# A change to a kernel

A Trainium2 kernel in Tile. Each change is traced through the code before it is run; then its result is given, and at the end why.

## The inputs

From the reference program:

~~~python
D_MODEL = 1024
BATCH = 1
SEQ = 256
DEPTH = 2
CTX_LEN = 256
GRID_W = 64
HEAD_DIM = 64
NA_HEADS = 6
NA_WIN_H = 8
NA_WIN_W = 16
NA_QBLK_W = 16
NA_KBLK_W = NA_QBLK_W + NA_WIN_W
SW_HEADS = 6
SW_KV_HEADS = 2
SW_WINDOW = 128
SW_BLOCK = 128
CONV_DIM = 256
CONV_WIDTH = 31
D_FF = 2816
ROPE_BASE = 10000.0
EPS = 1e-6
NEG_INF = -1e30
N_BRANCH = 3
N_MOD = 9
A_DIM = NA_HEADS * HEAD_DIM
B_Q_DIM = SW_HEADS * HEAD_DIM
B_KV_DIM = SW_KV_HEADS * HEAD_DIM
IN_DIM = 3 * A_DIM + B_Q_DIM + 2 * B_KV_DIM + 2 * CONV_DIM + N_BRANCH * D_MODEL
SPLIT_POINTS = (A_DIM, 2 * A_DIM, 3 * A_DIM, 3 * A_DIM + B_Q_DIM,
                3 * A_DIM + B_Q_DIM + B_KV_DIM, 3 * A_DIM + B_Q_DIM + 2 * B_KV_DIM,
                3 * A_DIM + B_Q_DIM + 2 * B_KV_DIM + 2 * CONV_DIM)
kernel_name = 'hybrid_natten_swa_conformer_prefix_dit_block'
_drawn_inputs = setup_inputs
def setup_inputs(seed: int = 0) -> dict:
    key = jax.random.key(seed)
    ks = jax.random.split(key, 32)
    f32 = jnp.float32
    D = D_MODEL
    nrm = lambda k, shape, fan_in: jax.random.normal(k, shape, f32) * fan_in ** -0.5
    small = lambda k, shape, s: jax.random.normal(k, shape, f32) * s
    return {
        'x': jax.random.normal(ks[0], (BATCH, SEQ, D), f32),
        'c': jax.random.normal(ks[1], (BATCH, D), f32),
        'ctx': jax.random.normal(ks[2], (BATCH, CTX_LEN, D), f32),
        'c_ctx': jax.random.normal(ks[3], (D,), f32),
        'w_ada': nrm(ks[4], (DEPTH, D, N_MOD * D), D),
        'b_ada': small(ks[5], (DEPTH, N_MOD * D), 0.02),
        'norm_g': 1.0 + small(ks[6], (DEPTH, 3, D), 0.05),
        'w_ffn1_gu': nrm(ks[7], (DEPTH, D, 2 * D_FF), D),
        'w_ffn1_down': nrm(ks[8], (DEPTH, D_FF, D), D_FF),
        'w_ffn2_gu': nrm(ks[9], (DEPTH, D, 2 * D_FF), D),
        'w_ffn2_down': nrm(ks[10], (DEPTH, D_FF, D), D_FF),
        'w_in': nrm(ks[11], (DEPTH, D, IN_DIM), D),
        'b_gate': small(ks[12], (DEPTH, N_BRANCH * D), 0.02),
        'na_rpb': small(ks[13], (DEPTH, NA_HEADS, 2 * NA_WIN_H - 1, 2 * NA_WIN_W - 1), 0.1),
        'sw_sink': small(ks[14], (DEPTH, SW_HEADS), 0.5),
        'conv_dw_w': nrm(ks[15], (DEPTH, CONV_WIDTH, CONV_DIM), CONV_WIDTH),
        'conv_dw_b': small(ks[16], (DEPTH, CONV_DIM), 0.02),
        'conv_ln_g': 1.0 + small(ks[17], (DEPTH, CONV_DIM), 0.05),
        'conv_ln_b': small(ks[18], (DEPTH, CONV_DIM), 0.02),
        'w_out_a': nrm(ks[19], (DEPTH, A_DIM, D), A_DIM),
        'w_out_b': nrm(ks[20], (DEPTH, B_Q_DIM, D), B_Q_DIM),
        'w_out_c': nrm(ks[21], (DEPTH, CONV_DIM, D), CONV_DIM),
        'w_out': nrm(ks[22], (DEPTH, D, D), D),
        'final_g': 1.0 + small(ks[23], (D,), 0.05),
    }
def setup_inputs(seed=0):
    import zlib
    import numpy as np
    out = dict(_drawn_inputs(seed))
    spreads = {}
    factors = {'b_gate': 8.0,
     'na_rpb': 8.0,
     'sw_sink': 8.0,
     'conv_dw_b': 7.482,
     'conv_ln_g': 3.814,
     'conv_ln_b': 8.0}
    for name, (base, spread) in spreads.items():
        noise = np.random.default_rng([zlib.crc32(name.encode()), seed]).standard_normal(out[name].shape)
        drawn = base * np.exp(spread * noise) if base else spread * noise
        out[name] = __import__('jax').numpy.asarray(drawn.astype(out[name].dtype))
    for name, factor in factors.items():
        out[name] = (out[name] * factor).astype(out[name].dtype)
    return out
~~~

## The kernel

This version passes the check below. Parts that the changes do not touch are left out, as marked.

~~~python
from collections import deque
from contextlib import ExitStack
from itertools import cycle
import numpy as np
import concourse.bass as bass
import concourse.tile as tile
from concourse import mybir
from concourse._compat import with_exitstack
F32 = mybir.dt.float32
F32R = mybir.dt.float32r
AF = mybir.ActivationFunctionType
ALU = mybir.AluOpType
AX = mybir.AxisListType
P = 128
D = 1024
KD = 8
NX = 256
NT = 512
DEPTH = 2
DFF = 2816
KF = 22
GRID_W = 64
WIN_W = 16
HD = 64
CONV_W = 31
CPAD = CONV_W // 2
EPS = 1e-6
NEG = -1e30
NMOD = 9
MT = NMOD * KD
QSCALE = HD ** -0.5
QA, KA, VA, QB, KB, VB, U, GT = 0, 384, 768, 1152, 1536, 1664, 1792, 2304
QB_ORDER = (0, 3, 1, 4, 2, 5)
V_C = 0
V_BADA = V_C + 2 * KD
V_NG = V_BADA + DEPTH * MT
V_FG = V_NG + DEPTH * 3 * KD
V_BG = V_FG + KD
V_CW = V_BG + DEPTH * 24
V_CB = V_CW + DEPTH * 2 * CONV_W
V_LG = V_CB + DEPTH * 2
V_LB = V_LG + DEPTH * 2
V_SK = V_LB + DEPTH * 2
# ... lines 44 to 52 stand in the diff
WB, WS = 8, 4
W_AHEAD = 3
N_AFTER = 300
N_EARLY = 2
N_WT = DEPTH * (2 * (2 * KF * KD + KD * KF) + 42 * KD + KD * (3 + 3 + 2) + KD * KD)
ADA_W = (KF - 2) * 2 * KD + 6 * KF
# ... lines 59 to 78 stand in the diff
    nc = tc.nc
    cpool = ctx.enter_context(tc.tile_pool(name="cpool", bufs=1))
    rawp = ctx.enter_context(tc.tile_pool(name="rawp", bufs=N_RAWP))
    whp = ctx.enter_context(tc.tile_pool(name="whp", bufs=N_WHP))
    wlp = ctx.enter_context(tc.tile_pool(name="wlp", bufs=N_WLP))
    slots = ctx.enter_context(tc.tile_pool(name="slots", bufs=N_SLOTS))
    small = ctx.enter_context(tc.tile_pool(name="small", bufs=8))
    psum = ctx.enter_context(tc.tile_pool(name="psum", bufs=8, space=bass.MemoryType.PSUM))
    plan = []
    uid = [0]
    def nm(s):
        uid[0] += 1
        return f"{s}_{uid[0]}"
    def S(dt=F32, name="s"):
        return slots.tile([P, 2 * NQ], dt, tag="s", name=nm(name))
    def S2(name):
        return S(F32R, name + "h"), S(F32R, name + "l")
    def ring(n, dt, name):
        return cycle([S(dt, name) for _ in range(n)])
    def PS(name="ps"):
        return psum.tile([P, NT], F32, tag="ps", name=nm(name))
    def f32(ap):
        return ap.bitcast(F32)
    def split(hi, lo, src):
        nc.scalar.activation(out=hi, in_=src, func=AF.Copy)
        nc.vector.tensor_tensor(out=lo, in0=src, in1=f32(hi), op=ALU.subtract)
    hx, hc = slice(0, NX), slice(NX, NT)
    half = (hx, hc)
    vt = cpool.tile([P, V_N], F32, name="vt")
# ... lines 108 to 111 left out
    ident = cpool.tile([P, P], F32, name="ident")
# ... lines 113 to 131 left out
        return cpool.tile([P, PH_N], F32, tag="phase", name=nm("phase"))
    mod, modA, modG = [], [], []
    for l in range(DEPTH):
        mod.append(cpool.tile([P, MT, 2], F32, name=f"mod{l}"))
        modA.append(cpool.tile([P, 3, KD, 2], F32, name=f"modA{l}"))
        modG.append(cpool.tile([P, 3, KD, 2], F32, name=f"modG{l}"))
# ... lines 138 to 160 left out
    def ada_first(ch, raws):
        for h in range(2):
# ... lines 163 to 174 left out
            pt = PS("adat")
# ... lines 176 to 185 left out
    class Ada:
        def __init__(self):
            self.n = 0
            self.rows = None
# ... lines 190 to 194 left out
        def run(self, n):
            for _ in range(n):
                l, t = divmod(self.n + 16, MT)
                if t % KD == 0:
                    self.acc = small.tile([P, KD, 2, 2], F32, tag="macc", name=nm("macc"), bufs=2)
                raw = rawp.tile([P, D], F32, tag="raw", name=nm("araw"))
                nc.sync.dma_start(raw, adaT[self.n])
                for s in range(2):
                    for h in range(2):
                        c = slice(h * NT, (h + 1) * NT)
                        nc.vector.tensor_tensor_reduce(
                            out=junk, in0=raw[:, c], in1=self.rows[:, s, c], scale=1.0, scalar=0.0,
                            op0=ALU.mult, op1=ALU.add, accum_out=self.acc[:, t % KD, s, h:h + 1],
                        )
                self.n += 1
                if t % KD == KD - 1:
                    c = slice(t + 1 - KD, t + 1)
                    m = mod[l][:, c, :]
                    nc.vector.tensor_tensor(out=m, in0=self.acc[..., 0], in1=self.acc[..., 1], op=ALU.add)
                    o = V_BADA + l * MT
                    nc.vector.tensor_tensor(
                        out=m, in0=m, in1=vt[:, o + c.start:o + c.stop].unsqueeze(2).to_broadcast([P, KD, 2]),
                        op=ALU.add,
                    )
                    mod_chunk(l, t // KD)
    ada = Ada()
    class Stream:
        def __init__(self):
            self.pos = 0
            self.made = 0
            self.ahead = 0
            self.blks = deque()
            self.raws = deque()
            self.loaded = 0
        def load(self):
            raw = rawp.tile([P, WB * P], F32, tag="raw", name=nm("raw"))
# ... lines 231 to 233 left out
        def make(self):
# ... lines 235 to 239 left out
            hi = whp.tile([P, WS * P], F32R, tag="wh", name=nm("wh"))
            lo = wlp.tile([P, WS * P], F32R, tag="wl", name=nm("wl"))
# ... lines 242 to 257 left out
        def wide(self, name, l, r, cs):
            o = (self.pos % WS) * P
            for c in cs:
                self.one(name, l, r, c)
            n = len(cs)
            return self.blks[0][0][:, o:o + n * P], self.blks[0][1][:, o:o + n * P]
    W = Stream()
    def mm3(ps, w, x, start, stop):
        (wh, wl), (xh, xl) = w, x
        nc.tensor.matmul(ps, wh, xh, start=start, stop=False)
        nc.tensor.matmul(ps, wh, xl, start=False, stop=False)
        nc.tensor.matmul(ps, wl, xh, start=False, stop=stop)
# ... lines 270 to 275 left out
        for _ in steps(*a):
            pass
    def inv_root(groups, nt, unit):
        pt = PS("sums")
# ... lines 280 to 302 left out
    class Norm:
        def __init__(self, l, br, sets):
            self.l, self.br, self.sets = l, br, sets
            self.nq = NX * len(sets)
            self.n_first = N_FIRST[len(sets)]
            self.Q = [None] * KD
            self.sq = None
            self.rs = None
            self.H = None
        def square(self, k, eng=None):
            full = slice(0, self.nq)
# ... lines 314 to 322 left out
        def scale(self, k):
            l, br, n = self.l, self.br, len(self.sets)
            qh, ql = S2("q")
            for s in self.sets:
                A = modA[l][:, br, k, s:s + 1]
# ... lines 328 to 341 left out
        def first(self, fns, n):
            wts = [f() for f in fns[:n]]
            pss = [[PS("f") for _ in self.sets] for _ in wts]
# ... lines 345 to 370 left out
        def parts(self, p):
            out = []
            t = S(name="fs")
            for s in self.sets:
                b = small.tile([P, 1], F32, tag="fb", name=nm("fb"), bufs=16)
                nc.vector.tensor_copy(b, p[s][:, NX:NX + 1])
                sl = half[s]
# ... lines 378 to 380 left out
        def hidden(self, ks):
            l, br = self.l, self.br
            full = slice(0, self.nq)
            for k in ks:
                h, lo = S2("H")
                t = S(name="nt")
                self.H.append((h, lo))
                if k >= KD - N_POOL:
                    nc.gpsimd.tensor_tensor(out=t[:, full], in0=R[k][:, full], in1=self.rs[:, full], op=ALU.mult)
                    for s in self.sets:
                        nc.scalar.activation(
                            out=t[:, half[s]], in_=t[:, half[s]], func=AF.Identity,
                            bias=shift(l, br, k, s), scale=modA[l][:, br, k, s:s + 1],
# ... lines 394 to 396 left out
                for s in self.sets:
                    sl = half[s]
# ... lines 399 to 402 left out
                for s in self.sets:
                    sl, B = half[s], shift(l, br, k, s)
# ... lines 405 to 418 left out
    class FirstNorm(Norm):
        def scale(self, k):
            qh, ql = S2("q")
            for s in self.sets:
                A, sl = modA[0][:, 0, k, s:s + 1], half[s]
# ... lines 424 to 432 left out
        def done(self):
            in_order(self.begin, self.end, N_AFTER)
        def blocks(self, fns):
            wts, pss, gens, res = [], [], [], []
# ... lines 437 to 529 left out
    def ffn(l, br, norm, nxt, ada_end=None):
        name = "w_ffn1" if br == 0 else "w_ffn2"
        sets = norm.sets
        full = slice(0, NX * len(sets))
# ... lines 534 to 546 left out
        for i in range(KF):
# ... lines 548 to 554 left out
            if len(a) < len(b):
                ps, sl, _ = a[0]
                a = [(ps[:, half[s]], half[s], None) for s in sets]
            if len(b) < len(a):
                ps, sl, _ = b[0]
                b = [(ps[:, half[s]], half[s], None) for s in sets]
            for pa, pb in zip(a, b):
                sl = pa[1]
                if pa[2] is None:
                    nc.scalar.activation(out=g[:, sl], in_=pa[0], func=AF.Silu)
                else:
                    t, _, bias = pa
# ... lines 567 to 569 left out
                else:
                    t, _, bias = pb
                    nc.vector.scalar_tensor_tensor(
                        out=g[:, sl], in0=t, scalar=bias, in1=g[:, sl], op0=ALU.add, op1=ALU.mult)
            split(gh[:, full], gl[:, full], g[:, full])
            G.append((gh, gl))
            ada.run(bg(i))
        if isinstance(norm, FirstNorm):
            norm.done()
        project(l, br, name + "_down", G, sets, nxt, lambda f: bg(KF + f))
    def middle(l, norm, nxt):
        last = l == DEPTH - 1
        full = slice(0, NT)
        qs = hx if last else full
        nst = 1 if last else 2
        sets = [0] if last else [0, 1]
        nu = 2 if last else 3
        def pair(name):
            if not last:
                return S2(name)
            t = S(F32R, name)
            return t[:, hx], t[:, hc]
        ph = phase()
# ... lines 593 to 600 stand in the diff
            return W.col("w_in", l, c)
        cols = [KA + j * P for j in range(3)] + [U + 256, U]
        fb = norm.first([lambda c=c: w_in(c) for c in cols], 3)
# ... lines 604 to 618 stand in the diff
            nc.vector.tensor_scalar(out=b, in0=b, scalar1=0.5, scalar2=None, op0=ALU.mult)
            nc.scalar.activation(out=sg[:, sl], in_=t, func=AF.Tanh, bias=b, scale=0.5)
            nc.gpsimd.tensor_scalar(
                out=sg[:, sl], in0=sg[:, sl], scalar1=1.0, scalar2=1.0, op0=ALU.mult, op1=ALU.add)
            t, sl, b = pu
            nc.vector.scalar_tensor_tensor(
                out=hp[:, 0, s, CPAD:CPAD + NX], in0=t, scalar=b, in1=sg[:, sl], op0=ALU.add, op1=ALU.mult)
        H = norm.H
        def block(c, sl):
            ps = PS("b")
            for _ in steps(ps, w_in(c), H, sl):
                yield
            return ps
        def now(gen):
            while True:
                try:
                    next(gen)
                except StopIteration as e:
                    return e.value
        pg = now(block(U + 256 + P, qs))
        sg = S(name="sg")
        nc.scalar.activation(out=sg[:, qs], in_=pg[:, qs], func=AF.Tanh, scale=0.5)
        pu = now(block(U + P, qs))
        nc.vector.scalar_tensor_tensor(
            out=hp[:, 1, :nst, CPAD:CPAD + NX],
            in0=sg[:, qs].rearrange("p (s t) -> p s t", t=NX), scalar=1.0,
            in1=pu[:, qs].rearrange("p (s t) -> p s t", t=NX), op0=ALU.add, op1=ALU.mult,
        )
        due = []
        def after(n, fn):
            due.append([n * (2 if last else 1), fn])
        def tick(n=1):
            for d in due:
                d[0] -= n
            while due and due[0][0] <= 0:
                due.pop(0)[1]()
        def flush():
            while due:
                due.pop(0)[1]()
        yc = []
        def conv():
            accs = [S(name="cacc") for _ in range(2)]
            cw = small.tile([P, 2 * CONV_W], F32, tag="cw", name=nm("cw"), bufs=1)
# ... lines 662 to 697 stand in the diff
                return next(taps)
            def mean():
                pm = PS("cmean")
                for c in range(2):
                    nc.tensor.matmul(pm[:, qs], onesC, accs[c][:, qs], start=c == 0, stop=c == 1)
                for c in range(2):
                    nc.vector.tensor_tensor(out=accs[c][:, qs], in0=accs[c][:, qs], in1=pm[:, qs], op=ALU.subtract)
                    q = new("csq")
                    nc.scalar.activation(out=q[:, qs], in_=accs[c][:, qs], func=AF.Square)
                    sq.append(q)
                after(8, sums)
            def sums():
                gen.append(inv_rms(sq, qs.stop, onesC[:, 0:1], res, new))
                next(gen[0])
                after(8, rest)
            def rest():
                next(gen[0], None)
                for c in range(2):
                    t = accs[c]
                    og, ob = V_LG + l * 2 + c, V_LB + l * 2 + c
# ... lines 718 to 721 left out
                    nc.gpsimd.tensor_scalar(
                        out=t[:, qs], in0=t[:, qs], scalar1=1.0, scalar2=vt[:, ob:ob + 1], op0=ALU.mult, op1=ALU.add)
                    g = new("cg")
                    nc.scalar.activation(out=g[:, qs], in_=t[:, qs], func=AF.Tanh, scale=0.5)
                    nc.vector.scalar_tensor_tensor(
                        out=t[:, qs], in0=g[:, qs], scalar=1.0, in1=t[:, qs], op0=ALU.add, op1=ALU.mult)
                    h, lo = pair("yc")
                    nc.scalar.activation(out=h[:, qs], in_=t[:, qs], func=AF.Copy, scale=0.5)
                    nc.vector.scalar_tensor_tensor(
                        out=lo[:, qs], in0=t[:, qs], scalar=0.5, in1=f32(h[:, qs]), op0=ALU.mult, op1=ALU.subtract)
                    yc.append((h, lo))
            after(10, mean)
        cv = conv()
        def run(gen, n):
            for _ in range(n):
                if next(gen, "end") == "end":
                    return
        pvs = [PS("v") for _ in range(4)]
        for k in range(KD):
            w = W.wide("w_in", l, k * P, (VA, VA + P, VA + 2 * P, VB))
# ... lines 742 to 770 stand in the diff
            for i in range(4):
                r, o = slice(i * 32, (i + 1) * 32), slice((i ^ 1) * 32, ((i ^ 1) + 1) * 32)
                nc.vector.scalar_tensor_tensor(
                    out=t[r, hx], in0=ps[o, hx], scalar=scale, in1=sinT[r], op0=ALU.mult, op1=ALU.mult)
            nc.gpsimd.tensor_tensor(out=z[:, hx], in0=z[:, hx], in1=cosT, op=ALU.mult)
            nc.gpsimd.tensor_tensor(out=z[:, hx], in0=z[:, hx], in1=t[:, hx], op=ALU.add)
            return z
# ... lines 778 to 801 stand in the diff
            pg = yield from block(GT + b * D + f * P, qs)
            g = S(name="gate")
            o = b * KD + f
            nc.scalar.activation(out=g[:, qs], in_=pg[:, qs], func=AF.Tanh, bias=hb[:, o:o + 1], scale=0.5)
            gates[b, f] = g
        def merge(b, f):
            if (b, f) not in gates:
                yield from gate(b, f)
            g = gates.pop((b, f))
            ys = (ya, yb, yc)[b]
            if b == 2 and not ys:
                run(cv, 1 << 20)
                flush()
            if b == 1:
                wts = [W.one("w_out_b_perm", l, j, f * P) for j in range(3)]
            else:
                wts = W.col("w_out_a" if b == 0 else "w_out_c", l, f * P, len(ys))
            ps = PS("mo")
            yield from steps(ps, wts, ys, qs)
            nc.vector.scalar_tensor_tensor(
                out=g[:, qs], in0=g[:, qs], scalar=1.0, in1=ps[:, qs], op0=ALU.add, op1=ALU.mult)
            if M[f] is None:
                M[f] = g
            elif b != 1:
                nc.gpsimd.tensor_tensor(out=M[f][:, qs], in0=M[f][:, qs], in1=g[:, qs], op=ALU.add)
            else:
                nc.vector.tensor_tensor(out=g[:, qs], in0=M[f][:, qs], in1=g[:, qs], op=ALU.add)
                h, lo = pair("m")
                split(h[:, qs], lo[:, qs], g[:, qs])
# ... lines 831 to 905 stand in the diff
                    nc.scalar.activation(out=st[:, 4:4 + n], in_=st[:, 0:n], func=AF.Exp, bias=vt[:, o:o + 1])
                    nc.vector.tensor_tensor(
# ... lines 908 to 969 stand in the diff
            for _ in range(n):
                done += 1
# ... lines 972 to 987 stand in the diff
        for n in range(N + LA):
            if n < N:
                h, u = us[n]
                while len((qa, qb)[h.kind]) <= h.j or (h.kind and not kb):
# ... lines 992 to 1005 stand in the diff
                h.pv()
                tick(2)
        W.ahead = 0
        step(1 << 20)
        for f in range(KD):
            now(merge(1, f))
        project(l, 1, "w_out", M, sets, nxt)
    put_off = []
    def held(fn, k):
        if put_off:
            f, j = put_off.pop()
            f(j)
        if fn:
            put_off.append((fn, k))
    both = [0, 1]
    norm = FirstNorm(0, 0, both)
    norm.n_first = N_FIRST[0]
    for l in range(DEPTH):
        last = l == DEPTH - 1
        nxt = Norm(l, 1, both)
        ffn(l, 0, norm, nxt.tile, ADA_END[2 * l])
        norm, nxt = nxt, Norm(l, 2, [0] if last else both)
        middle(l, norm, nxt.tile)
        norm = nxt
        if not last:
# ... lines 1031 to 1033 left out
        else:
            nxt = Norm(l, 3, [0])
            rows = phase()
# ... lines 1037 to 1039 left out
            def final(k):
                nxt.square(k)
                pt = PS("fin")
# ... lines 1043 to 1052 left out
    for t in range(2):
        for h in range(2):
            o = fin[t][h][:, :NT]
            if h:
                nc.scalar.activation(out=o, in_=o, func=AF.Copy, scale=sd[:, t:t + 1])
            else:
                nc.vector.tensor_scalar(out=o, in0=o, scalar1=sd[:, t:t + 1], scalar2=None, op0=ALU.mult)
            nc.sync.dma_start(out[t * P:(t + 1) * P, h * NT:(h + 1) * NT], o)
    assert (len(plan), ada.n) == (N_WT, N_ADA), (len(plan), N_WT, ada.n)
    return plan
def feature_tiles(v):
    v = np.asarray(v)
    return np.ascontiguousarray(v.reshape(-1, P).T)
def constants():
    c = np.zeros((P, C_N), np.float32)
    p = np.arange(P)
    t = np.arange(NX)
    row = (t // GRID_W).astype(np.float32)
    col = (t % GRID_W).astype(np.float32)
    nf = HD // 4
    inv = np.float32(10000.0) ** (-np.arange(nf, dtype=np.float32) / np.float32(nf))
    ang = np.concatenate([row[:, None] * inv, col[:, None] * inv], axis=-1)
    cos, sin = np.cos(ang), np.sin(ang)
# ... lines 1076 to 1088 stand in the diff
    tok = np.concatenate([a["x"][0], a["ctx"][0]], axis=0)
    xT = np.ascontiguousarray(tok.T.reshape(KD, P, NT).transpose(1, 0, 2))
    cc = np.stack([a["c"][0], a["c_ctx"]], axis=-1)
    cvec = np.ascontiguousarray(cc.reshape(KD, P, 2).transpose(1, 0, 2)).reshape(P, 2 * KD)
    cw = a["conv_dw_w"].reshape(DEPTH, CONV_W, 2, P).transpose(3, 0, 2, 1).reshape(P, -1)
    sink = np.broadcast_to(a["sw_sink"].reshape(1, -1), (P, DEPTH * 6))
    vec = np.concatenate(
        [cvec, feature_tiles(a["b_ada"]), feature_tiles(a["norm_g"]), feature_tiles(a["final_g"]),
         feature_tiles(a["b_gate"]), cw, feature_tiles(a["conv_dw_b"]), feature_tiles(a["conv_ln_g"]),
         feature_tiles(a["conv_ln_b"]), sink], axis=1)
    assert vec.shape == (P, V_N)
# ... lines 1100 to 1105 stand in the diff
    for i, (name, l, r, c) in enumerate(plan):
        if name == "w_in_qb":
            w = a["w_in"][l]
            hs = QB_ORDER[2 * c:2 * c + 2]
            blk = np.concatenate([w[r:r + P, QB + h * HD:QB + (h + 1) * HD] for h in hs], axis=1)
        elif name == "w_out_b_perm":
            w = a["w_out_b"][l]
            hs = QB_ORDER[2 * r:2 * r + 2]
            blk = np.concatenate([w[h * HD:(h + 1) * HD, c:c + P] for h in hs], axis=0)
        else:
            blk = a[name][l, r:r + P, c:c + P]
        ws[i // WB, :, i % WB] = blk
    ada0 = np.ascontiguousarray(a["w_ada"][0][:, :2 * D].reshape(KD, P, 2, 2, NT).transpose(2, 3, 0, 1, 4))
    adaT = a["w_ada"].transpose(0, 2, 1).reshape(DEPTH * MT, P, D)
    return {
        "xT": xT, "vec": np.ascontiguousarray(vec), "ident_d": np.eye(P, dtype=np.float32), "const": constants(),
        "crow": np.stack([a["c"][0], a["c_ctx"]]), "gfin": a["final_g"][None], "rpb": rpb,
        "ws": ws.reshape(N_WT // WB, P, WB * P),
        "ada0": ada0, "adaT": np.ascontiguousarray(adaT[16:]),
# ... lines 1125 to 1142 left out
~~~

## The check

Each version is built for the chip and then run in the instruction-level simulator with its race detector on. The run must end, and the outputs must be finite and agree with the reference within bounds. A version can fail by a data race, a semaphore race, a deadlock, NaN or inf, wrong values, a read of memory that it has not written, or a refusal by the build. The simulator fills memory that was never written with NaN and refuses most reads of bytes that still belong to an earlier tile. Tile gives a tile its slot at its first write; tiles of one tag take their slots in the order in which the code first writes them, while other ready work may be reordered; a deadlock over slots is found when the kernel is built.

## Change 1, to the kernel above

~~~diff
--- before.py
+++ after.py
@@ -44,9 +44,8 @@
 V_N = V_SK + DEPTH * 6
 C_COS = 0
 C_SIN = C_COS + NX
-C_MNA = C_SIN + NX
-C_MSW = C_MNA + GRID_W
-C_N = C_MSW + 2 * NX
+C_MSW = C_SIN + NX
+C_N = C_MSW + 3 * NX
 SEG = NX + 2 * CPAD
 PH_N = C_N + 2 * 2 * SEG
 NQ = NX + 2
@@ -59,20 +58,19 @@
 ADA_END = (48, 88, 128)
 N_ADA = DEPTH * MT - 16
 N_SLOTS = 62
-LOOKAHEAD = 2
-N_TAP = 6
+LOOKAHEAD = 1
+N_TAP = 3
 N_TB = 2
 N_RAWP = 4
 N_WLP = 7
 N_WHP = 8
-N_YF = 1
 N_ROT = 4
-N_PF = 4
+N_PF = 6
 N_PT = 8
 N_POOL = 2
-N_CPOOL = 18
-CV_PACE = (3, 2)
-EARLY = (2, 8)
+CV_V = (1, 1)
+CV_PACE = (2, 2)
+EARLY = (8, 16)
 N_FIRST = {0: 3, 1: 7, 2: 5}
 @with_exitstack
 def dit_block_kernel(ctx, tc, xT, vec, ident_d, const, crow, gfin, rpb, ws, ada0, adaT, out):
@@ -593,8 +591,7 @@
         nc.gpsimd.dma_start(ph[:, :C_N], const)
         cosT = ph[:, C_COS:C_COS + NX]
         sinT = ph[:, C_SIN:C_SIN + NX]
-        mna = ph[:, C_MNA:C_MNA + GRID_W]
-        msw = ph[:, C_MSW:C_MSW + 2 * NX].rearrange("p (u k) -> p u k", u=2)
+        msw = ph[:, C_MSW:C_MSW + 3 * NX].rearrange("p (u k) -> p u k", u=3)
         nc.gpsimd.memset(ph[:, C_N:], 0.0)
         hp = ph[:, C_N:].rearrange("p (c s t) -> p c s t", c=2, s=2)
         def w_in(c):
@@ -604,15 +601,12 @@
         rows = (slice(0, HD), slice(HD, P))
         ka = []
         for parts in fb[:3]:
-            kt = [S(F32R, "ka") for _ in range(2)]
+            kh, kl = S2("ka")
             for t, sl, b in parts:
-                for s, r in enumerate(rows):
-                    o = rows[1 - s]
-                    nc.scalar.activation(out=kt[s][r, sl], in_=t[r], func=AF.Identity, bias=b[r])
-                    nc.vector.scalar_tensor_tensor(
-                        out=kt[s][o, sl], in0=t[r], scalar=b[r], in1=f32(kt[s][r, sl]),
-                        op0=ALU.add, op1=ALU.subtract)
-            ka.append(kt)
+                nc.scalar.activation(out=kh[:, sl], in_=t, func=AF.Identity, bias=b)
+                nc.vector.scalar_tensor_tensor(
+                    out=kl[:, sl], in0=t, scalar=b, in1=f32(kh[:, sl]), op0=ALU.add, op1=ALU.subtract)
+            ka.append((kh, kl))
         sg = S(name="sg")
         for s, (pg, pu) in enumerate(zip(fb[3][:nst], fb[4])):
             t, sl, b = pg
@@ -662,36 +656,21 @@
             o = V_CW + l * 2 * CONV_W
             nc.vector.tensor_scalar(
                 out=cw, in0=vt[:, o:o + 2 * CONV_W], scalar1=0.5, scalar2=None, op0=ALU.mult)
-            side, taps = None, ring(N_TAP, F32, "ctap")
-            nv = CONV_W - N_CPOOL
+            taps = ring(N_TAP, F32, "ctap")
             def wide(t):
                 return t[:, qs].rearrange("p (s t) -> p s t", t=NX)
-            def tap(c, j):
-                o = c * CONV_W + j
-                return hp[:, c, :nst, j:j + NX], cw[:, o:o + 1]
-            order = [(0, j) for j in range(CONV_W)]
-            for j in range(nv):
-                order.insert(2 * j + 1, (1, j))
-            for m, (c, j) in enumerate(order):
-                acc = accs[c]
-                x, w = tap(c, j)
-                if j == 0:
-                    ob = V_CB + l * 2 + c
-                    nc.vector.tensor_scalar(
-                        out=wide(acc), in0=x, scalar1=w, scalar2=vt[:, ob:ob + 1], op0=ALU.mult, op1=ALU.add)
-                else:
-                    nc.vector.scalar_tensor_tensor(
-                        out=wide(acc), in0=x, scalar=w, in1=wide(acc), op0=ALU.mult, op1=ALU.add)
-                if m % 2 and m // 2 < N_CPOOL:
-                    x, w = tap(1, nv + m // 2)
-                    t = S(name="cside") if side is None else next(taps)
-                    nc.scalar.activation(out=wide(t), in_=x, func=AF.Copy, scale=w)
-                    if side is None:
-                        side = t
+            for j in range(CONV_W):
+                for c in range(2):
+                    acc, o = accs[c], c * CONV_W + j
+                    x, w = hp[:, c, :nst, j:j + NX], cw[:, o:o + 1]
+                    if j == 0:
+                        ob = V_CB + l * 2 + c
+                        nc.vector.tensor_scalar(
+                            out=wide(acc), in0=x, scalar1=w, scalar2=vt[:, ob:ob + 1], op0=ALU.mult, op1=ALU.add)
                     else:
-                        nc.gpsimd.tensor_tensor(out=side[:, qs], in0=side[:, qs], in1=t[:, qs], op=ALU.add)
-                yield
-            nc.gpsimd.tensor_tensor(out=accs[1][:, qs], in0=accs[1][:, qs], in1=side[:, qs], op=ALU.add)
+                        nc.vector.scalar_tensor_tensor(
+                            out=wide(acc), in0=x, scalar=w, in1=wide(acc), op0=ALU.mult, op1=ALU.add)
+                    yield
             sq, res = [], []
             gen = []
             def new(name):
@@ -742,29 +721,19 @@
             for t in range(4):
                 c = slice(t * P, (t + 1) * P)
                 mm3(pvs[t], (H[k][0][:, c], H[k][1][:, c]), w, k == 0, k == KD - 1)
-            run(cv, CV_PACE[l])
-        V = [[S(F32R, "v") for _ in range(2)] for _ in range(4)]
+            run(cv, CV_V[l])
+        V = [S2("v") for _ in range(4)]
         for t in range(4):
-            for j in range(4):
-                c = slice(t % 2 * NX, (t % 2 + 1) * NX)
-                d = V[j][t // 2][:, c].rearrange("p (s h d) -> p h s d", s=2, h=2)
-                split(d[:, 0], d[:, 1], pvs[t][:, j * P:(j + 1) * P].rearrange("p (s d) -> p s d", s=2))
+            split(*(v[:, :NT] for v in V[t]), pvs[t])
         qa, qb, kb = [], [], []
-        def heads_tiles(name):
-            if not last:
-                return [S(F32R, name) for _ in range(2)]
-            t = S(F32R, name)
-            return [t[:, hx], t[:, hc]]
         def query(j):
             ps = yield from block(QA + j * P, qs)
-            qd, ql = heads_tiles("qd"), S(F32R, "ql")
-            for s, r in enumerate(rows):
-                for o in (r, rows[1 - s]):
-                    nc.scalar.activation(out=qd[s][o, qs], in_=ps[r, qs], func=AF.Copy, scale=QSCALE)
-                nc.vector.scalar_tensor_tensor(
-                    out=ql[r, qs], in0=ps[r, qs], scalar=QSCALE, in1=f32(qd[s][r, qs]),
-                    op0=ALU.mult, op1=ALU.subtract)
-            qa.append((qd, ql))
+            qh, ql = pair("q")
+            nc.scalar.activation(out=qh[:, qs], in_=ps[:, qs], func=AF.Copy, scale=-QSCALE)
+            nc.vector.scalar_tensor_tensor(
+                out=ql[:, qs], in0=ps[:, qs], scalar=-QSCALE, in1=f32(qh[:, qs]),
+                op0=ALU.mult, op1=ALU.subtract)
+            qa.append((qh, ql))
         def rope(ps, scale, sl):
             z, t = next(rots), next(rots)
             nc.scalar.activation(out=z[:, sl], in_=ps[:, sl], func=AF.Copy, scale=scale)
@@ -778,24 +747,16 @@
         def key_b():
             ps = yield from block(KB, full)
             z = rope(ps, 1.0, full)
-            kd, kl = [S(F32R, "kd") for _ in range(2)], S(F32R, "kl")
-            for s, r in enumerate(rows):
-                nc.scalar.activation(out=kd[s][r, full], in_=z[r, full], func=AF.Copy)
-                nc.vector.tensor_copy(kd[s][rows[1 - s], full], f32(kd[s][r, full]))
-                nc.vector.tensor_tensor(
-                    out=kl[r, full], in0=z[r, full], in1=f32(kd[s][r, full]), op=ALU.subtract)
-            kb.append((kd, kl))
+            kh, kl = S2("kb")
+            split(kh[:, full], kl[:, full], z[:, full])
+            kb.append((kh, kl))
         def query_b(j):
             ps = PS("qb")
             yield from steps(ps, [W.one("w_in_qb", l, k * P, j) for k in range(KD)], H, qs)
-            z = rope(ps, QSCALE, qs)
-            qx = heads_tiles("qx")
-            for s, r in enumerate(rows):
-                o = rows[1 - s]
-                nc.scalar.activation(out=qx[s][r, qs], in_=z[r, qs], func=AF.Copy)
-                nc.vector.tensor_tensor(
-                    out=qx[s][o, qs], in0=z[r, qs], in1=f32(qx[s][r, qs]), op=ALU.subtract)
-            qb.append(qx)
+            z = rope(ps, -QSCALE, qs)
+            qh, ql = pair("qx")
+            split(qh[:, qs], ql[:, qs], z[:, qs])
+            qb.append((qh, ql))
         M = [None] * KD
         gates = {}
         def gate(b, f):
@@ -831,75 +792,72 @@
                 M[f] = (h, lo)
         ya, yb = [], []
         pfs, pts = ring(N_PF, F32, "pf"), ring(N_PT, F32R, "pt")
-        tbs, yfs, rots = ring(N_TB, F32, "tb"), ring(N_YF, F32, "yf"), ring(N_ROT, F32, "rot")
+        tbs, rots = ring(N_TB, F32, "tb"), ring(N_ROT, F32, "rot")
         hb = small.tile([P, 24], F32, tag="hb", name=nm("hb"), bufs=2)
         o = V_BG + l * 24
         nc.vector.tensor_scalar(out=hb, in0=vt[:, o:o + 24], scalar1=0.5, scalar2=None, op0=ALU.mult)
         nsink = small.tile([P, 6], F32, tag="nsink", name=nm("nsink"), bufs=2)
         o = V_SK + l * 6
         nc.vector.tensor_scalar(out=nsink, in0=vt[:, o:o + 6], scalar1=-1.0, scalar2=None, op0=ALU.mult)
-        class Head:
-            def __init__(self, kind, j, s):
-                self.kind, self.j, self.s = kind, j, s
-                self.rows = slice(s * HD, (s + 1) * HD)
+        class Pair:
+            def __init__(self, kind, j):
+                self.kind, self.j = kind, j
                 self.tb = None
+                self.pf = {}
+                self.p = [{} for _ in range(2)]
             def bias(self):
                 if self.kind or self.tb is not None:
                     return
-                t = next(tbs)
-                nc.scalar.dma_start(t[:, :6 * GRID_W], rpb[l, 2 * self.j + self.s])
-                v = t[:, :6 * GRID_W].rearrange("p (u x) -> p u x", x=GRID_W)
-                nc.gpsimd.tensor_tensor(
-                    out=v, in0=v, in1=mna.unsqueeze(1).to_broadcast([P, 6, GRID_W]), op=ALU.add)
-                self.tb = t
+                self.tb = []
+                for s in range(2):
+                    t = next(tbs)
+                    v = t[:, :6 * GRID_W]
+                    nc.scalar.dma_start(v, rpb[l, 2 * self.j + s])
+                    nc.scalar.activation(out=v, in_=v, func=AF.Copy, scale=-1.0)
+                    self.tb.append(t)
             def qk(self, u):
-                r, s = self.rows, self.s
-                if self.kind == 0:
-                    (qd, ql), kt = qa[self.j], ka[self.j][s]
-                    terms = ((qd[s], kt), (ql[r], kt[r]))
+                qh, ql = (qb if self.kind else qa)[self.j]
+                kh, kl = kb[0] if self.kind else ka[self.j]
+                pss = [PS("sc") for _ in range(2)]
+                if u < 2:
+                    jobs = [(slice(0, NT), slice(u * P, (u + 1) * P), full)]
                 else:
-                    qt, (kd, kl) = qb[self.j][s], kb[0]
-                    terms = ((qt, kd[s]), (qt[r], kl[r]))
-                ps = PS("sc")
-                if u < 2:
-                    jobs = [(ps, slice(u * P, (u + 1) * P), full)]
-                else:
-                    jobs = [(ps[:, i * NX:(i + 1) * NX], slice(NX + i * P, NX + (i + 1) * P), hc) for i in range(2)]
+                    jobs = [(half[i], slice(NX + i * P, NX + (i + 1) * P), hc) for i in range(2)]
                 for o, c, k in jobs:
-                    for i, (a, b) in enumerate(terms):
-                        nc.tensor.matmul(o, a[:, c], b[:, k], start=i == 0, stop=i == 1)
-                return ps
-            def soft(self, u, ps):
+                    for i, (a, b) in enumerate(((qh, kh), (qh, kl), (ql, kh))):
+                        for s, r in enumerate(rows):
+                            nc.tensor.matmul(pss[s][:, o], a[r, c], b[r, k], start=i == 0, stop=i == 2)
+                return pss
+            def soft(self, u, pss):
+                self.pf[u] = [self.soft_one(u, s, ps) for s, ps in enumerate(pss)]
+            def soft_one(self, u, s, ps):
                 pf = next(pfs)
                 st = small.tile([P, 8], F32, tag="st", name=nm("st"))
                 n = 1 if u < 2 else 2
                 w = NT // n
-                h = self.j + 3 * self.s
-                if u < 2:
-                    add = self.tb[:, (2 - 2 * u) * GRID_W:(6 - 2 * u) * GRID_W] if self.kind == 0 else msw[:, u]
-                    nc.vector.tensor_reduce(out=st[:, 4:5], in_=ps[:, hc], axis=AX.X, op=ALU.max)
+                h = self.j + 3 * s
+                if u < 2 and self.kind == 0:
+                    nc.vector.tensor_reduce(out=st[:, 4:5], in_=ps[:, hc], axis=AX.X, op=ALU.min)
                     nc.vector.tensor_tensor_reduce(
-                        out=ps[:, hx], in0=ps[:, hx], in1=add, scale=1.0, scalar=st[:, 4:5],
-                        op0=ALU.add, op1=ALU.max, accum_out=st[:, 0:1],
+                        out=ps[:, hx], in0=ps[:, hx], in1=self.tb[s][:, (2 - 2 * u) * GRID_W:(6 - 2 * u) * GRID_W],
+                        scale=1.0, scalar=st[:, 4:5], op0=ALU.add, op1=ALU.min, accum_out=st[:, 0:1],
                     )
-                    if self.kind == 0:
-                        nc.vector.tensor_scalar(
-                            out=st[:, 0:1], in0=st[:, 0:1], scalar1=-1.0, scalar2=None, op0=ALU.mult)
-                    else:
-                        nc.vector.tensor_scalar(
-                            out=st[:, 0:1], in0=st[:, 0:1], scalar1=-1.0, scalar2=nsink[:, h:h + 1],
-                            op0=ALU.mult, op1=ALU.min)
+                elif u < 2:
+                    v = ps.rearrange("p (n k) -> p n k", n=2)
+                    nc.vector.tensor_tensor_reduce(
+                        out=v, in0=v, in1=msw[:, u::2 - u, :][:, :2], scale=1.0, scalar=nsink[:, h:h + 1],
+                        op0=ALU.add, op1=ALU.min, accum_out=st[:, 0:1],
+                    )
                 else:
                     nc.vector.tensor_reduce(
-                        out=st[:, 0:2], in_=ps.rearrange("p (n k) -> p n k", n=2), axis=AX.X, op=ALU.max, negate=True
-                    )
+                        out=st[:, 0:2], in_=ps.rearrange("p (n k) -> p n k", n=2), axis=AX.X, op=ALU.min)
                     if self.kind == 1:
                         nc.vector.tensor_scalar(
                             out=st[:, 0:2], in0=st[:, 0:2], scalar1=nsink[:, h:h + 1], scalar2=None, op0=ALU.min)
                 for i in range(n):
                     nc.scalar.activation(
                         out=pf[:, i * w:(i + 1) * w], in_=ps[:, i * w:(i + 1) * w], func=AF.Exp,
-                        bias=st[:, i:i + 1], accum_out=st[:, 2 + i:3 + i],
+                        bias=st[:, i:i + 1], scale=-1.0, accum_out=st[:, 2 + i:3 + i],
                     )
                 if self.kind == 1:
                     o = V_SK + l * 6 + h
@@ -908,62 +866,62 @@
                         out=st[:, 2:2 + n], in0=st[:, 2:2 + n], in1=st[:, 4:4 + n], op=ALU.add)
                 nc.vector.reciprocal(out=st[:, 6:6 + n], in_=st[:, 2:2 + n])
                 for i in range(n):
-                    nc.gpsimd.tensor_scalar(
-                        out=pf[:, i * w:(i + 1) * w], in0=pf[:, i * w:(i + 1) * w],
-                        scalar1=st[:, 6 + i:7 + i], scalar2=0.0, op0=ALU.mult, op1=ALU.add,
-                    )
+                    c = slice(i * w, (i + 1) * w)
+                    nc.scalar.activation(out=pf[:, c], in_=pf[:, c], func=AF.Copy, scale=st[:, 6 + i:7 + i])
                 return pf
-            def turn(self, u, pf):
-                pt = PS("pt")
-                for i in range(4):
-                    nc.tensor.transpose(pt[:, i * P:(i + 1) * P], pf[:, i * P:(i + 1) * P], ident)
+            def turn(self, u):
                 if u == 0:
-                    self.loc, self.ctx = [[next(pts) for _ in range(2)] for _ in range(2)]
-                if u < 2:
-                    for dst, c in ((self.loc, hx), (self.ctx, hc)):
-                        h, lo = (t[:, :NT].rearrange("p (i q) -> p i q", i=2)[:, :, u * P:(u + 1) * P] for t in dst)
-                        split(h, lo, pt[:, c].rearrange("p (i q) -> p i q", i=2))
-                else:
-                    self.cc = [next(pts) for _ in range(2)]
-                    h, lo = (t[:, :NT].rearrange("p (i q c) -> p i q c", i=2, q=2) for t in self.cc)
-                    split(h, lo, pt.rearrange("p (q i c) -> p i q c", q=2, i=2))
+                    return
+                for s in range(2):
+                    if u == 1:
+                        jobs = [("loc", [(u, 0, i) for i in range(2) for u in range(2)]),
+                                ("ctx", [(u, NX, i) for i in range(2) for u in range(2)])]
+                    else:
+                        jobs = [("cc", [(2, q * NX, i) for i in range(2) for q in range(2)])]
+                    for name, parts in jobs:
+                        pt = PS("pt")
+                        for n, (v, o, i) in enumerate(parts):
+                            nc.tensor.transpose(
+                                pt[:, n * P:(n + 1) * P], self.pf[v][s][:, o + i * P:o + (i + 1) * P], ident)
+                        h, lo = next(pts), next(pts)
+                        split(h[:, :NT], lo[:, :NT], pt)
+                        self.p[s][name] = (h, lo)
             def pv(self):
                 po = PS("pv")
-                v = V[self.j] if self.kind == 0 else V[3]
-                r, s = self.rows, self.s
-                def mul(sl, p, t0, start, stop):
-                    for i in range(2):
-                        t = t0 + i
-                        c = (t % 2) * NX + s * P
-                        k = slice(i * NX, (i + 1) * NX)
-                        for h in range(2):
-                            nc.tensor.matmul(
-                                po[:, sl], v[t // 2][:, c:c + P], p[h][:, k],
-                                start=start and i == 0 and h == 0, stop=stop and i == 1 and h == 1)
-                mul(hx, self.loc, 0, True, False)
-                mul(hx, self.ctx, 2, False, True)
+                j = 3 if self.kind else self.j
+                def mul(sl, jobs):
+                    n = len(jobs) * 6
+                    m = 0
+                    for name, t0 in jobs:
+                        for i in range(2):
+                            k = slice(i * NX, (i + 1) * NX)
+                            for a, b in ((0, 0), (0, 1), (1, 0)):
+                                for s in range(2):
+                                    c = j * P + s * HD
+                                    nc.tensor.matmul(
+                                        po[rows[s], sl], V[t0 + i][a][:, c:c + HD], self.p[s][name][b][:, k],
+                                        start=m == 0, stop=m == n - 1)
+                                m += 1
+                mul(hx, [("loc", 0), ("ctx", 2)])
                 if not last:
-                    mul(hc, self.cc, 2, True, True)
-                ys = ya if self.kind == 0 else yb
-                if s == 0:
-                    ys.append(pair("y"))
-                y = next(yfs)
-                nc.scalar.activation(out=y[r, qs], in_=po[HD:, qs], func=AF.Copy)
-                nc.vector.tensor_tensor(out=y[r, qs], in0=po[:HD, qs], in1=y[r, qs], op=ALU.add)
-                h, lo = ys[self.j]
-                split(h[r, qs], lo[r, qs], y[r, qs])
+                    mul(hc, [("cc", 2)])
+                h, lo = pair("y")
+                split(h[:, qs], lo[:, qs], po[:, qs])
+                (yb if self.kind else ya).append((h, lo))
                 npv[0] += 1
         npv = [0]
         def chain(*gens):
             for g in gens:
                 yield from g
+        early = [(b, f) for b in (2, 0, 1) for f in range(KD)][:EARLY[l]]
         fill = chain(
             query(2), key_b(), query_b(0), query_b(1), query_b(2),
-            *(gate(2, f) for f in range(EARLY[l])),
+            *(gate(b, f) for b, f in early),
             *(merge(2, f) for f in range(KD)), *(merge(0, f) for f in range(KD)),
         )
-        nfill = 5 * 8 + KD * (KD + 2) + KD * (KD + 3)
-        before_a = 5 * 8 + KD * (KD + 2)
+        n_early = 5 * KD + len(early) * KD
+        before_a = n_early + sum(2 + KD * ((2, f) not in early) for f in range(KD))
+        nfill = before_a + sum(3 + KD * ((0, f) not in early) for f in range(KD))
         done = 0
         def step(n):
             nonlocal done
@@ -972,16 +930,16 @@
                 if next(fill, "end") == "end":
                     flush()
                     return
+                if done % CV_PACE[l] == 0:
+                    run(cv, 1)
+                tick()
+        us = [(h, u) for h in (Pair(kind, j) for kind in range(2) for j in range(3)) for u in range(nu)]
+        us[0][0].bias()
+        for n, _ in enumerate(chain(query(0), query(1))):
+            if n % CV_PACE[l] == 0:
                 run(cv, 1)
-                tick()
-        us = [(Head(kind, j, s), range(nu)) for kind in range(2) for j in range(3) for s in range(2)]
-        us = [(h, u) for h, r in us for u in r]
-        us[0][0].bias()
-        for _ in chain(query(0), query(1)):
-            run(cv, 1)
         LA = LOOKAHEAD
         N = len(us)
-        probs = {}
         def u_last(n):
             return us[n][1] == nu - 1
         W.ahead = W_AHEAD
@@ -992,14 +950,14 @@
                     step(1)
                 if u == nu - 1 and n + 1 < N:
                     us[n + 1][0].bias()
-                probs[n] = h.soft(u, h.qk(u))
+                h.soft(u, h.qk(u))
                 tick()
             want = nfill * (n + 1) // (N + LA)
-            if npv[0] < 6:
+            if npv[0] < 3:
                 want = min(want, before_a)
             if 0 <= n - LA < N:
                 h, u = us[n - LA]
-                h.turn(u, probs.pop(n - LA))
+                h.turn(u)
                 tick()
             step(max(want - done, 0))
             if 0 <= n - LA < N and u_last(n - LA):
@@ -1076,13 +1034,9 @@
     d = p % HD
     c[:, C_COS:C_COS + NX] = cos.T[d % 32]
     c[:, C_SIN:C_SIN + NX] = np.where((d < 32)[:, None], -sin.T[d % 32], sin.T[d % 32])
-    q = p % GRID_W
-    w0 = np.clip(q - WIN_W // 2, 0, GRID_W - WIN_W)[:, None]
-    x = np.arange(GRID_W)[None]
-    c[:, C_MNA:C_MNA + GRID_W] = np.where((x >= w0) & (x < w0 + WIN_W), 0.0, NEG)
     k = np.arange(P)[None]
-    c[:, C_MSW + P:C_MSW + 2 * P] = np.where(k <= p[:, None], 0.0, NEG)
-    c[:, C_MSW + 2 * P:C_MSW + 3 * P] = np.where(k >= p[:, None], 0.0, NEG)
+    c[:, C_MSW + P:C_MSW + 2 * P] = np.where(k <= p[:, None], 0.0, -NEG)
+    c[:, C_MSW + 2 * P:C_MSW + 3 * P] = np.where(k >= p[:, None], 0.0, -NEG)
     return c
 def pack(inputs, plan):
     a = {k: np.asarray(v) for k, v in inputs.items()}
@@ -1100,6 +1054,10 @@
     pad = np.zeros((DEPTH, 6, 15, P), a["na_rpb"].dtype)
     pad[..., 48:79] = a["na_rpb"]
     toep = np.lib.stride_tricks.sliding_window_view(pad, GRID_W, axis=-1)[..., GRID_W - 1::-1, :]
+    q = np.arange(GRID_W)[:, None]
+    w0 = np.clip(q - WIN_W // 2, 0, GRID_W - WIN_W)
+    x = np.arange(GRID_W)[None]
+    toep = np.where((x >= w0) & (x < w0 + WIN_W), toep, np.float32(NEG))
     rpb = np.stack([toep[:, :, 5 - rr:11 - rr].transpose(0, 1, 3, 2, 4) for rr in range(2)], axis=2)
     rpb = np.ascontiguousarray(rpb).reshape(DEPTH, 6, P, 6 * GRID_W)
     ws = np.empty((N_WT // WB, P, WB, P), np.float32)
~~~

### Trace

1. Hunks in diff order.
   - Constants: the mask column `C_MNA` goes and `C_MSW` grows to 3 blocks of 256. `LOOKAHEAD` becomes 1, `N_TAP` 3, `N_PF` 6. `N_TB` = 2 and `N_PT` = 8 stand unchanged. Pacing and `EARLY` change.
   - Phase tile: `msw` is viewed with u=3.
   - `ka`: a hi/lo pair per j replaces two packed per-head tiles.
   - `conv`: all 62 taps move to VectorE; the side accumulator and its GpSimd adds go.
   - `V`, `query`, `key_b`, `query_b`: plain hi/lo pairs, with negated queries.
   - `Pair` replaces `Head`: it holds both heads s, two score banks, two `tb`, two `pf` per unit, and probabilities in `self.p[s]`.
   - `soft_one`, `turn`, `pv`: rewritten with min and negation, batched transposes and 64-column outputs.
   - Fill counts and the main loop: 6 pairs by `nu` units.
   - Host: masks become +1e30, and `rpb` carries the window mask.

2. Masks. `msw[:, u::2 - u, :][:, :2]` gives blocks 0 and 2 for u=0, and blocks 1 and 2 for u=1. The host writes columns 128 to 255 (end of block 0) and 256 to 383 (start of block 1); block 2 stays zero for context keys. Scores are negated, so +1e30 with `ALU.min` and `scale=-1.0` gives exp(score − max), and a masked key gives exp(−1e30) = 0. The rpb mask is NEG on the host, and `scale=-1.0` on the loaded tile turns it to +1e30. Signs agree.

3. `qk` banks. Could the two row tiles (partitions 0-63 and 64-127) write one PSUM bank at once? Each s writes `pss[s]`, a separate `PS("sc")`, and a psum tile takes a whole 2 KiB bank. For u=2 the second job's `start` comes after the first job's `stop` in the same bank, so the bits it clears belong to a finished group. TensorE issues matmuls in program order.

4. `pv` bank. Both s write one bank, at partitions 0-63 and 64-127. The Trainium skill's PSUM page states that `first_mm` clears bits only over the quadrants the matmul writes, so the start for s=1 leaves s=0's group alone. For `hx`, n = 12 and m runs 0 to 11: 2 names × 2 blocks × 3 terms. `hc` starts once `hx` has stopped. The accumulation is sound, provided its operands are.

5. `pf` ring of 6. Layer 0: n=0 writes tiles 0,1; n=1 writes 2,3; n=2 writes 4,5, then `turn(1)` reads 0 to 3. n=3 rewrites 0,1 after that. Layer 1: n=2 writes 4,5, then `turn(1)` of the first pair reads 0 to 3; n=3 rewrites 0,1. Six suffice.

6. `pt` ring of 8: how many tiles does one pair hold until `pv`? `turn` returns at u=0. At u=1, for s=0 `h, lo = next(pts), next(pts)` takes tiles 0,1 for "loc" and 2,3 for "ctx"; for s=1 it takes 4,5 and 6,7. That is 8.
   At u=2, which exists in layer 0 because `nu = 2 if last else 3`, "cc" takes two more per s: s=0 takes 0,1 and s=1 takes 2,3. One pair thus needs 12.
   `h.pv()` runs only under `u_last(n - LA)`, that is, at n=3 and after `turn(2)` of the first pair. So `self.p[0]["loc"]` names tiles 0,1, now holding the context-query probabilities of head s=0, and `self.p[0]["ctx"]` names 2,3, holding those of head s=1. The old `Head` took 6 per head, which fitted in 8.
   Can ordering save the old bytes? The rewrite precedes the read in the code on the same tile objects, so the tracked dependency makes `pv` read the later write. No race arises, and the value is the wrong one.

7. Effect of step 6. For all 256 x tokens of layer 0, head s=0 multiplies V by context-token probabilities in place of its own window and context ones. The next pair starts its 8 tiles at index 4 and loses four of them likewise. The bytes are finite softmax values, so nothing becomes NaN. Half the heads of both attention kinds are wrong for the x tokens.

8. `tb` ring of 2. Each pair's `bias()` takes both tiles. In layer 0, n=2 (u=2) calls `us[3][0].bias()`, which rewrites them; u=2 reads no `tb`, and u=0 and u=1 were already done. In layer 1 `nu` is 2: at n=1, `us[n + 1][0].bias()` stands before `h.soft(u, h.qk(u))`. Heads 2 and 3 are loaded into the tiles of heads 0 and 1, and then `soft_one` with u=1 adds `self.tb[s]`. Query block 1 of pair 0 gets the next pair's bias; pair 1 gets pair 2's at n=3. At n=5 the next pair is kind 1, and `bias` returns. This is a second wrong value, with `na_rpb` scaled by 8.

9. Projections. `V[t]` holds tokens t·128 on partitions, and column j·128+s·64 matches `W.wide`'s order VA, VA+P, VA+2P, VB. In layer 1 `pair` splits one tile into `hx` and `hc`, and `qs` is `hx`, so 256 columns fit. `kl` takes `in0=t, scalar=b` over the full 128 partitions, and its `f32(kh)` is written on the line above. All are written before they are read.

10. `conv`. 62 yields: 8 in the V loop, 8 in `query(0)` and `query(1)`, and the rest every second fill step. Any remainder is drained by `run(cv, 1 << 20)` before `merge(2, ...)` reads `yc`. `mean` takes two of the three taps for `sq`; how many `inv_rms` takes is in lines left out, so reuse there is undecided.

11. Slots. `ka` holds 6 as before; `qa` falls from 9 to 6 and `kb` from 3 to 2 in layer 0. `yf`, the side tile and three taps go; `pf` adds two, and early gates rise from 2 to 8 and from 8 to 16. The total against 62 cannot be formed, since lines with other slot tiles are left out. A slot deadlock is possible and not shown.

12. Forecast. Wrong values are certain once the kernel runs: `N_PT` = 8 against 12 tiles per pair in layer 0 is met first, then `N_TB` = 2 in layer 1. Only a slot deadlock at the build would come before them, and the printed lines do not establish one. The expected result is finite output that disagrees with the reference.

Verdict before the run: it gives wrong values (chance of passing: 3 in 100).

### Result

The version deadlocked.

~~~text
DeadlockException: Deadlock detected!
Tile phase_1386_7566 (needed by I-7567, InstTensorCopy from kernel.py::190) is waiting for a slot of tag 'phase' of pool 'cpool' (bufs=1); all of that tag's slots are held by phase_637_3439.
Tile raw_1059_5735 (needed by I-5736, InstDMACopy from kernel.py::229) is waiting for a slot of tag 'raw' of pool 'rawp' (bufs=4); all of that tag's slots are held by raw_1009_5439, raw_1025_5528, raw_1039_5613, raw_1045_5649.
Tile wl_1024_5525 (needed by I-5527, InstTensorTensor from kernel.py::102) is waiting for a slot of tag 'wl' of pool 'wlp' (bufs=7); all of that tag's slots are held by wl_1006_5420, wl_1011_5442, wl_966_5168, wl_970_5201, wl_973_5207, wl_990_5315, wl_995_5337.
Tile wh_1026_5530 (needed by I-5532, InstActivation from kernel.py::101) is waiting for a slot of tag 'wh' of pool 'whp' (bufs=8); all of that tag's slots are held by wh_1005_5419, wh_1010_5441, wh_1023_5524, wh_965_5167, wh_969_5200, wh_972_5206, wh_989_5314, wh_994_5336.
Tile ctap_749_3992 (needed by I-5291, InstTensorScalarPtr from kernel.py::292) is waiting for a slot of tag 's' of pool 'slots' (bufs=62); all of that tag's slots are held by Hh_664_3639, Hh_667_3648, Hh_670_3657, Hh_673_3666, Hh_685_3696, Hh_688_3705, Hh_691_3714, Hh_694_3722, Hl_665_3640, Hl_668_3649, Hl_671_3658, Hl_674_3667, Hl_686_3697, Hl_689_3706, Hl_692_3715, Hl_695_3723, cacc_744_3986, cacc_745_3987, ctap_747_3990, ctap_748_3991, gate_896_4742, gate_911_4843, gate_918_4884, gate_931_4959, gate_945_5061, gate_960_5158, gate_967_5197, gate_981_5277, kbh_843_4394, kbl_844_4395, pf_775_41 [cut]
If the tiles on a line above must be live at the same time, raise bufs= for their tag or give some of them another tag.
  line 1097, in kernel: plan = program(nc)
  line 1091, in program: with tile.TileContext(nc) as tc:
~~~

## Trying a fix

`ctap_749`, the third tap, wants a 63rd slot of tag `s`. The list is cut after `pf`; recounted at `merge(2, 0)`, n=9: H 16, V 8, `kb` 2, `qb` 6, `pf` 6, `pt` 8, `ya` 4, gates 8, `cacc` 2, taps 2, making 62. Phase, `raw`, `wl` and `wh` likely only queue behind it. `EARLY` set it off: eight gates precede the conv tail, while three `qb` pairs wait unused; 16 overfills layer 1 too. Making keys and queries of kind 1 after `merge(2, ...)` removes `kb`, `qb` and `rot` from that point without new memory. Steps 6 and 8 hold as well: `pv` must use `loc` and `ctx` before `cc` takes their tiles, and `bias` must follow `soft`.

~~~diff
--- before.py
+++ after.py
@@ -65,5 +65,5 @@
 N_WLP = 7
 N_WHP = 8
-N_ROT = 4
+N_ROT = 2
 N_PF = 6
 N_PT = 8
@@ -71,5 +71,5 @@
 CV_V = (1, 1)
 CV_PACE = (2, 2)
-EARLY = (8, 16)
+EARLY = (8, 8)
 N_FIRST = {0: 3, 1: 7, 2: 5}
 @with_exitstack
@@ -887,6 +887,8 @@
                         split(h[:, :NT], lo[:, :NT], pt)
                         self.p[s][name] = (h, lo)
-            def pv(self):
-                po = PS("pv")
+            def pv(self, u):
+                if u == 1:
+                    self.po = PS("pv")
+                po = self.po
                 j = 3 if self.kind else self.j
                 def mul(sl, jobs):
@@ -903,7 +905,10 @@
                                         start=m == 0, stop=m == n - 1)
                                 m += 1
-                mul(hx, [("loc", 0), ("ctx", 2)])
-                if not last:
+                if u == 1:
+                    mul(hx, [("loc", 0), ("ctx", 2)])
+                else:
                     mul(hc, [("cc", 2)])
+                if u < nu - 1:
+                    return
                 h, lo = pair("y")
                 split(h[:, qs], lo[:, qs], po[:, qs])
@@ -916,7 +921,9 @@
         early = [(b, f) for b in (2, 0, 1) for f in range(KD)][:EARLY[l]]
         fill = chain(
-            query(2), key_b(), query_b(0), query_b(1), query_b(2),
+            query(2),
             *(gate(b, f) for b, f in early),
-            *(merge(2, f) for f in range(KD)), *(merge(0, f) for f in range(KD)),
+            *(merge(2, f) for f in range(KD)),
+            key_b(), query_b(0), query_b(1), query_b(2),
+            *(merge(0, f) for f in range(KD)),
         )
         n_early = 5 * KD + len(early) * KD
@@ -949,7 +956,7 @@
                 while len((qa, qb)[h.kind]) <= h.j or (h.kind and not kb):
                     step(1)
+                h.soft(u, h.qk(u))
                 if u == nu - 1 and n + 1 < N:
                     us[n + 1][0].bias()
-                h.soft(u, h.qk(u))
                 tick()
             want = nfill * (n + 1) // (N + LA)
@@ -961,6 +968,6 @@
                 tick()
             step(max(want - done, 0))
-            if 0 <= n - LA < N and u_last(n - LA):
-                h.pv()
+            if 0 <= n - LA < N and u:
+                h.pv(u)
                 tick(2)
         W.ahead = 0
~~~

In layer 0 the conv tail now falls at fill step 73, n=6, and peaks near 60 slots; later `merge(0, ...)` peaks near 61 of 62. Layer 1 stays lower. One PSUM bank is held from u=1 to u=2, likely well within 8. The `pt` and `tb` rewrites now follow their reads. The main risks are left-out lines of `inv_rms` that need more taps, a narrow slot margin, and faults the build had hidden. Chance of passing: 70 in 100.

The patched version was refused by the build.

~~~text
DOES NOT COMPILE: (Matmult: I-4529)Source Kernel "kernel:"File "kernel.py",line 903 [INTERNAL_ERROR] [NCC_IXCG864] ISA check failed
 6# 0x0000561F5EA8B59B in bin/walrus_driver
[cut]
~~~

### A second try, on top of the first

The run shows the slot deadlock gone: scheduling ended, and a fault that it hid now shows in code generation. The message is an ISA check on a Matmult, I-4529, at line 903, and its text is cut. Counted from the hunk at 866 with two lines added, 903 is the matmul in `pv`. Change 1 made it write `po[rows[s], sl]` from 64 columns of float32r V. The Trainium skill's PSUM page states that float32r matmuls force the full column-group mask; a 64-column output starting at partition 64 likely conflicts with it. The old `pv` used `c:c + P` and all 128 partitions. The repair can take that shape again: both heads' V columns against one head's probabilities, one bank per head, reading only `rows[s]`. K=64 in `qk` was already used before.

~~~diff
--- before.py
+++ after.py
@@ -889,5 +889,5 @@
             def pv(self, u):
                 if u == 1:
-                    self.po = PS("pv")
+                    self.po = [PS("pv") for _ in range(2)]
                 po = self.po
                 j = 3 if self.kind else self.j
@@ -900,7 +900,7 @@
                             for a, b in ((0, 0), (0, 1), (1, 0)):
                                 for s in range(2):
-                                    c = j * P + s * HD
+                                    c = j * P
                                     nc.tensor.matmul(
-                                        po[rows[s], sl], V[t0 + i][a][:, c:c + HD], self.p[s][name][b][:, k],
+                                        po[s][:, sl], V[t0 + i][a][:, c:c + P], self.p[s][name][b][:, k],
                                         start=m == 0, stop=m == n - 1)
                                 m += 1
@@ -912,5 +912,6 @@
                     return
                 h, lo = pair("y")
-                split(h[:, qs], lo[:, qs], po[:, qs])
+                for s, r in enumerate(rows):
+                    split(h[r, qs], lo[r, qs], po[s][r, qs])
                 (yb if self.kind else ya).append((h, lo))
                 npv[0] += 1
~~~

Every `pv` matmul again has 128 stationary columns and 128 output partitions, as in the passing version. Each head accumulates 12 matmuls for `hx` in its own bank, and its unused half is never read. Two PSUM banks instead of one stay held from u=1 to u=2; with two score banks and a fill block that remains below 8. Slot use is unchanged. Values have not yet been run, so a numerical fault could still appear. Chance of passing: 80 in 100.

The patched version passed the check.

The patch cures the slot deadlock and the refused matmul for the check; the patched version was not run on a chip. It gives up 8 of layer 1's 16 early gates, the bias load ahead of `soft` and 64-column outputs. No run tested the `pt`, `tb` or `EARLY` edits alone. "`EARLY` set it off" leaves out the conv pacing: `CV_V` and `CV_PACE` put the last of the 62 taps at fill step 92 in layer 0. "16 overfills layer 1 too" is unproven: no count and no run stands behind it. "wait unused": `qk` had read `qb[0]` by n=9. "`rot` from that point": none was held there.

## Why change 1 failed

The deciding rule is from the check: slots are taken at first write, in code order within a tag. Before the change, the conv generator had 44 steps in layer 0 and ended at fill step 5, so its tail came before any gate, and `N_PF` was 4. After it, the conv's 62 steps last to fill step 92, and the third tap is first written after all eight early gates.

The second fault is inferred, since the message's text is cut: float32r matmuls force all column groups, and change 1 placed one head's 64 columns at partition 64. That placement is the likely reason for the refusal; the passing patch changed the column count and the start partition together. The old `pv` sent 128 columns to 128 partitions.

On a chip. The build stops while the instructions are being ordered, so no program exists and nothing reaches a chip.

The trace in hindsight. Step 11 went wrong: "The total against 62 cannot be formed". At the flush in `merge` a lower bound can, and it is enough: these rings, pairs and gates are all in printed lines. Running `want` to n=9, which the trace never did, gives at least 62 before the third tap, which the `csq` and `cg` calls need whatever `inv_rms` takes. The step listed the changes in `qa`, `kb`, `pf` and gates without fixing a point in time: `ka` and `qa` are already free there, while two extra `pf` and all eight early gates remain.

Step 12's "the printed lines do not establish one" is false for the same reason, and its "Only a slot deadlock" overlooked the refusal in code generation. Step 4 followed the written-bits of the two halves, but never asked whether the build accepts a 64-column float32r output at partition 64.

Steps 6 and 8 stand from the code. The patched version mends both: `pv(u)` multiplies "loc" and "ctx" before `turn(2)` reuses their tiles, and `bias()` follows `soft`. Whether the fault of step 6 alone would fail the check is untested.

To carry over. When a change enlarges rings, starts gates earlier or delays a helper in a shared slot tag, count the live tiles at each point where new tiles (here the conv tail's taps) are first written, using the fill schedule to decide which are already released. When it also narrows a matmul's output, check the dtype against the column groups it may use.
